# A change to a kernel

A Trainium2 kernel in raw Bass. Each change is traced through the code before it is run; then its result is given, and at the end why.

## The inputs

From the reference program:

~~~python
D_MODEL = 1024
BATCH = 1
SEQ = 512
DEPTH = 2
CHUNK = 64
N_EVEN = (DEPTH + 1) // 2
N_ODD = DEPTH // 2
EPS = 1e-6
POOL_WIDTH = D_MODEL // 2
POOL_WINDOWS = (2, 4, 8, 16)
POOL_N_GROUPS = len(POOL_WINDOWS)
POOL_GROUP = POOL_WIDTH // POOL_N_GROUPS
ATT_HEAD_DIM = 64
ATT_HEADS = (D_MODEL // 2) // ATT_HEAD_DIM
ATT_WIDTH = ATT_HEADS * ATT_HEAD_DIM
ATT_PREV_CHUNKS = 8
REL_CLIP = 256
MIX_IN = POOL_WIDTH + 3 * ATT_WIDTH
MIX_OUT = POOL_WIDTH + ATT_WIDTH
SSM_EXPAND = 2
SSM_D_INNER = SSM_EXPAND * D_MODEL
SSM_HEAD_DIM = 64
SSM_HEADS = SSM_D_INNER // SSM_HEAD_DIM
SSM_GROUPS = 8
SSM_HEADS_PER_GROUP = SSM_HEADS // SSM_GROUPS
SSM_D_STATE = 128
SSM_D_CONV = 4
SSM_CONV_DIM = SSM_D_INNER + 2 * SSM_GROUPS * SSM_D_STATE
SSM_IN = SSM_D_INNER + SSM_CONV_DIM + SSM_HEADS
DT_MIN = 0.001
DT_MAX = 0.1
MOE_GROUPS = 4
MOE_EXPERTS_PER_GROUP = 8
MOE_EXPERTS = MOE_GROUPS * MOE_EXPERTS_PER_GROUP
MOE_TOP_K = 2
MOE_D_FF = D_MODEL // 8
CTX_LEN = 256
GRID_W = 64
def setup_inputs(seed=0):
    out = dict(first_inputs(seed))
    for name, value in second_inputs(seed + 1).items():
        if name != "x":
            out[name + "_2"] = value
    return out
def setup_inputs(seed=0):
    import zlib
    import numpy as np
    out = dict(_drawn_inputs(seed))
    spreads = {}
    factors = {'rel_bias': 3.024,
     'ssm_conv_b': 3.513,
     'moe_b_group': 4.255,
     'moe_b_expert': 4.02,
     'cf_conv_b_2': 8.0,
     'cf_ln_b_2': 8.0,
     'att_sink_2': 8.0}
    for name, (base, spread) in spreads.items():
        noise = np.random.default_rng([zlib.crc32(name.encode()), seed]).standard_normal(out[name].shape)
        drawn = base * np.exp(spread * noise) if base else spread * noise
        out[name] = jnp.asarray(drawn.astype(out[name].dtype))
    for name, factor in factors.items():
        out[name] = (out[name] * factor).astype(out[name].dtype)
    return out
~~~

## The kernel

This version passes the check below. Parts that the changes do not touch are left out, as marked.

~~~python
from contextlib import ExitStack, contextmanager
import concourse.bass as bass
from concourse import mybir
F32 = mybir.dt.float32
ALU = mybir.AluOpType
ACT = mybir.ActivationFunctionType
AX = mybir.AxisListType.X
P = 128
S = 512
L = 256
D = 1024
KD = D // P
# ... lines 13 to 24 left out
EW = 3 * KD * P
HELD = 6
DEEP = 3
# ... lines 28 to 58 left out
class Count:
    def __init__(self, eng, key, sems, old, new):
        self.eng, self.key, self.sems, self.old, self.new = eng, key, sems, old, new
# ... lines 62 to 65 left out
    def step(self, name=None):
        return self._bump(self.key, 1, name)
# ... lines 68 to 70 left out
        at = (key, self.loop_name, book[key])
# ... lines 72 to 77 left out
    def _value(self, at, lag=0):
# ... lines 79 to 85 left out
    def at(self, name, lag=0):
        return self._value(self.old[name], lag) if self.old else 1
    def own(self):
        return self._value(self.last)
    def doer(self, name):
        return self.sems(self.old[name][0] if self.old else self.key)
# ... lines 92 to 105 left out
        self.lane, self.n, self.l, self.parts, self.cut = lane, 0, 0, [], None
# ... lines 107 to 126 left out
        self.cut = self.n
# ... lines 128 to 134 left out
def program(nc, a, out, upto, old, new):
    ctx = ExitStack()
    with ctx:
# ... lines 138 to 158 left out
        AW = 29344
        arena = sb("arena", [P, AW])
        MODW = AW - 1024
# ... lines 162 to 173 left out
        tensor_done, scalar_done, vector_done, gpsimd_done = (
            sems("tensor_done"), sems("scalar_done"), sems("vector_done"), sems("gpsimd_done"))
# ... lines 176 to 194 left out
        def C(name, lo=0, n=None):
            o, w = CONST[name]
            return const[:, o + lo:o + (w if n is None else lo + n)]
        col_at = {}
        def col(name, j=0, n=1, rows=P):
            o, w = col_at[name]
            assert j + n <= w
            return cols[0:rows, o + j:o + j + n]
        _o = 0
        for _n, _w in (("zero", 1), ("one", 1), ("warm", 1), ("eps", 1), ("eps2", 1), ("mod", 96), ("mod2", 96), ("A", 8), ("A2", 8),
                       ("Dh", 16), ("nwh", 16), ("dtb", 1), ("negA", 1), ("lgf", 4), ("lgb", 4), ("lgfb", 4),
                       ("lgbb", 4), ("hb", 4), ("gate", 8), ("gate2", 8), ("epsg", 1), ("lng", 16), ("lnt", 16), ("stat", 64),
# ... lines 207 to 210 left out
        class Arena:
            def __init__(self, at=0, end=AW):
                self.at, self.end = at, end
            def take(self, *shape):
                n = 1
                for s in shape:
                    n *= s
                v = arena[:, self.at:self.at + n]
                self.at += n
                assert self.at <= self.end, (self.at, self.end)
                if len(shape) == 2:
                    v = v.rearrange("p (a b) -> p a b", b=shape[1])
                if len(shape) == 3:
                    v = v.rearrange("p (a b c) -> p a b c", b=shape[1], c=shape[2])
                return v
        def bank(name):
            return psum[:, old.get(("bank", name), 0), :]
# ... lines 228 to 237 left out
            return res[:, D * t:D * (t + 1)]
        def stage_on(n):
            return upto >= n
        m0 = Arena()
        vraw = m0.take(VT, P)
        xraw = m0.take(4, D)
        mA = Arena(end=MODW)
        aT = mA.take(8, S)
        qk = mA.take(8, S)
# ... lines 247 to 255 stand in the diff
        T_inA = mH.take(3, 4, S // 2)
        inA_sums = [mH.take(12, P) for _ in range(2)]
        mE = Arena()
        rows = mE.take(DEEP, D)
        y_rows = mE.take(DEEP, D)
        at_T = mE.at
        rowsT = mE.take(2, 8, P)
        h_tok = arena[:, 0:4 * D].rearrange("p (a b) -> p a b", b=D)
        y_tok = [h_tok, arena[:, 4 * D:8 * D].rearrange("p (a b) -> p a b", b=D)]
# ... lines 265 to 269 left out
        mW = Arena(at=at_T, end=at_e)
# ... lines 271 to 273 left out
        mW = Arena(at=at_e, end=mE.at)
# ... lines 275 to 296 left out
        held_at = MODW - 5 * EW
        assert mE.at <= held_at
        in_thirds = lambda t: [t[:, 0:D], t[:, D:2 * D], t[:, 2 * D:3 * D]]
        held = [in_thirds(arena[:, held_at + EW * i:held_at + EW * (i + 1)]) for i in (3, 4, 0, 1)]
        held.append([ring[:, i].rearrange("p k n -> p (k n)") for i in (RING2, RING2 + 1)]
                    + [square.rearrange("p a n -> p (a n)")[:, 0:D]])
        held.append([hT[:, 2 * i:2 * i + 2, 0:S] for i in range(3)])
        assert routed_at + EW <= held_at
# ... lines 305 to 485 left out
        def jobname(*x):
            return ("job",) + x
# ... lines 488 to 511 left out
        def _(eng):
# ... lines 513 to 516 left out
            def job(*name):
                name = jobname(*name)
                if pe.loop_name is None:
                    if st["kept"] and name[1] == "quad":
                        b = BANKS - 1
                    else:
                        if st["kept"] and st["j"] % BANKS == BANKS - 1:
                            st["j"] += 1
                        b = st["j"] % BANKS
                        st["j"] += 1
                    if b in held:
                        eng.wait_ge(pe.doer(("free",) + held[b]), pe.at(("free",) + held[b]))
                else:
                    l = st["l"]
                    b = (st["j"] + l) % BANKS
                    st["l"] += 1
                    if b in st["in"]:
                        eng.wait_ge(pe.doer(("free",) + st["in"][b]), pe.at(("free",) + st["in"][b]))
                    else:
                        last = old.get(("lastjobs", pe.loop_name), {})
                        if b in last:
                            eng.wait_ge(pe.doer(("free",) + last[b]), pe.at(("free",) + last[b], lag=1))
                    st["in"][b] = name
                held[b] = name
                new[("bank", name)] = b
                return psum[:, b, :], ("full",) + name
            def take(name=None):
                slot, use, _, _ = slots.next()
                if name is not None:
                    new[("slot", name)] = slot
                    new[("use", name)] = use
                eng.wait_ge(weights_landed[slot], pe.at(("landed",) + use))
                return ring[:, slot], ("freed",) + use
# ... lines 550 to 668 left out
                nc.tensor.transpose(b[:, 0:P], vraw[:, t, :], C("ident")).then_inc(tensor_done, pe.step(full))
# ... lines 670 to 673 left out
                    mm = nc.tensor.transpose(b[:, t * P:(t + 1) * P], xraw[:, t, k * P:(k + 1) * P], C("ident"))
# ... lines 675 to 685 left out
            def moe(l):
# ... lines 687 to 697 left out
                            mm = nc.tensor.transpose(b[:, j * P:(j + 1) * P], hT[:, 4 * half + j, t * P:(t + 1) * P], C("ident"))
# ... lines 699 to 705 left out
                    mm = nc.tensor.transpose(b[:, 36 * t:36 * t + 36], logitT[0:36, t * P:(t + 1) * P], C("ident")[0:36, 0:36])
# ... lines 707 to 719 left out
                    mm = nc.tensor.transpose(b[0:32, t * P:(t + 1) * P], r4[:, t, 0:32], C("ident"))
# ... lines 721 to 729 left out
                    mm = nc.tensor.transpose(b[:, 32 * t:32 * t + 32], slot_of[0:32, t * P:(t + 1) * P], C("ident")[0:32, 0:32])
# ... lines 731 to 748 left out
                def rows_T(i):
                    eng.wait_ge(rows_landed[i % DEEP], pe.at(("rows", l, i)))
# ... lines 751 to 754 left out
                            mm = nc.tensor.transpose(b[:, j * P:(j + 1) * P], rows[:, i % DEEP, k * P:(k + 1) * P], C("ident"))
# ... lines 756 to 771 left out
                def hid_T(i):
                    b, full = job("hidT", l, i)
                    eng.wait_ge(vector_done, pe.at(("hid", l, i)))
                    nc.tensor.transpose(b[:, 0:P], hid[:, i % 2, :], C("ident")).then_inc(tensor_done, pe.step(full))
# ... lines 776 to 799 left out
                        mm = nc.tensor.transpose(b[:, t * P:(t + 1) * P], y_tok[0][:, t, k * P:(k + 1) * P], C("ident"))
# ... lines 801 to 835 left out
            def half_product(bank_, lhs, rhs, start, name):
                for k in range(4):
                    mm = nc.tensor.matmul(bank_[:, 0:S // 2], lhs[:, k, :], rhs(k), start=(start and k == 0), stop=(k == 3),
                                          skip_group_check=True)
# ... lines 840 to 884 left out
            for c in range(2):
                linear(("inA", c), lambda k: hT[:, k, :], ready="n1_0" if c == 0 else None)
# ... lines 887 to 896 left out
            for k in range(KD):
                if k == 4:
                    quad_turn(2)
                b, full = job("cT", k)
                for t in range(2):
                    mm = nc.tensor.transpose(b[:, t * P:(t + 1) * P], craw[:, t, k * P:(k + 1) * P], C("ident"))
                mm.then_inc(tensor_done, pe.step(full))
            for c in range(4):
                eng.wait_ge(scalar_done, pe.at(("vA", c)))
                b, full = job("vtA", c)
# ... lines 907 to 951 stand in the diff
                linear(("outA", c), lambda k: aT[:, k, :])
                if c == 6:
                    quad_turn(3)
            if stage_on(2):
                quad_part(QUAD_MOE[0], 0)
                norm_sum("n2_0")
                moe(0)
            if stage_on(3):
# ... lines 960 to 970 left out
                for q in range(2):
                    for t in range(4):
                        mm = nc.tensor.transpose(b[:, 64 * t + 32 * q:64 * t + 32 * q + 32],
                                                 dtT[0:32, q, t * P:(t + 1) * P], C("ident")[0:32, 0:32])
# ... lines 975 to 980 left out
                def ssm_scores(g):
                    for cc in range(2):
                        eng.wait_ge(vector_done, pe.at(("ssm_in", g, f"x{cc}")))
                        b, full = job("xtok", g, cc)
                        for t in range(4):
                            mm = nc.tensor.transpose(b[:, t * P:(t + 1) * P], g_x[:, g % 2, cc, t * P:(t + 1) * P], C("ident"))
                        mm.then_inc(tensor_done, pe.step(full))
                    eng.wait_ge(vector_done, pe.at(("ssm_in", g, "B")))
                    eng.wait_ge(vector_done, pe.at(("ssm_in", g, "C")))
# ... lines 990 to 1140 left out
                                mm = nc.tensor.transpose(b[:, hh * P:(hh + 1) * P], pr2[pr_no(l, r)][:, hh, i * P:(i + 1) * P], C("ident"))
# ... lines 1142 to 1252 left out
                        mm = nc.tensor.transpose(b[:, k * P:(k + 1) * P], xT[:, 4 * hh + k, t * P:(t + 1) * P], C("ident"))
                    mm.then_inc(tensor_done, pe.step(full))
        @block.sync
        def _(eng):
# ... lines 1257 to 1282 left out
            def expert_put(l, *some):
                for e in some:
# ... lines 1285 to 1288 left out
                            eng.wait_ge(tensor_done, sp.at(("full",) + (jobname("ssm", 7, "z1", "x") if l else jobname("cT", KD - 1))))
                    elif e == 2:
                        eng.wait_ge(tensor_done, sp.at(("full",) + jobname("out" + "AM"[l], 0, "x")))
                    elif e == 4:
                        eng.wait_ge(tensor_done, sp.at(("full",) + jobname("quad", QUAD_MOE[l])))
                    elif e == 5:
                        eng.wait_ge(tensor_done, sp.at(("full",) + jobname("h_tok", l, 3, 1)))
                    w = a[f"moe_w_{l}"][e]
                    to = held[e % HELD]
                    if e % HELD < 4:
                        i = (3, 4, 0, 1)[e % HELD]
                        eng.dma_start(arena[:, held_at + EW * i:held_at + EW * (i + 1)], w).then_inc(expert_landed[e % HELD], sp.landing(f"expert_{e % HELD}", ("expert", l, e)))
# ... lines 1301 to 1378 left out
        def _(eng):
            ac = Count(eng, "scalar_done", sems, old, new)
            def act(out_, in_, f, bias=0.0, scale=1.0, **kw):
                if bias == 0.0 and f != ACT.Copy:
                    bias = col("zero", rows=out_.shape[0]) if out_.start_partition() == 0 else bias0(out_)
                return nc.scalar.activation(out_, in_, f, bias=bias, scale=scale, **kw)
# ... lines 1385 to 1388 left out
            def copy(out_, in_):
                return nc.scalar.activation(out_, in_, ACT.Copy)
            def evac(job_, out_, n=S, rows=None, name=None):
                j = jobname(*job_)
                eng.wait_ge(ac.doer(("full",) + j), ac.at(("full",) + j))
                b = bank(j)
                src = b[:, 0:n] if rows is None else b[rows[0]:rows[1], 0:n]
                copy(out_, src).then_inc(scalar_done, ac.step([("free",) + j] + ([name] if name else [])))
            def tanh_half(job_, out_, n=S, name=None):
                j = jobname(*job_)
                eng.wait_ge(tensor_done, ac.at(("full",) + j))
                act(out_, bank(j)[:, 0:n], ACT.Tanh, scale=0.5).then_inc(scalar_done, ac.step(name))
            def squares(name, src, wait, n=KD, ctxs=None, first=0):
                for k in range(first, first + n):
                    wait(k)
                    prev = sq_state["hist"]
                    if len(prev) >= 2:
                        eng.wait_ge(ac.doer(("sq_used",) + prev[-2]), ac.at(("sq_used",) + prev[-2]))
                    if n == 1 and prev:
                        eng.wait_ge(ac.doer(("sq_used",) + prev[-1]), ac.at(("sq_used",) + prev[-1]))
# ... lines 1409 to 1419 left out
            def inv_root(name, div, eps, x=True, c=False):
# ... lines 1421 to 1424 left out
                for tag, o, n in parts:
                    j = jobname("ss", name, tag)
                    eng.wait_ge(tensor_done, ac.at(("full",) + j))
                    act(rstd[:, o:o + n], bank(j)[:, 0:n], ACT.Ln, bias=eps, scale=1.0 / div).then_inc(scalar_done, ac.step(("free",) + j))
                eng.wait_ge(scalar_done, ac.own())
                for tag, o, n in parts:
                    act(rstd[:, o:o + n], rstd[:, o:o + n], ACT.Exp, scale=-0.5).then_inc(scalar_done, ac.step(("rstd", name, tag)))
# ... lines 1432 to 1434 left out
            eng.dma_start(col("dtb", rows=32), a["ssm_dt_bias"].rearrange("o h -> h o")).then_inc(dtb_landed, ac.landing("dtb", "dtb"))
            eng.dma_start(col("negA", rows=32), a["ssm_A_log"].rearrange("o h -> h o")).then_inc(A_log_landed, ac.landing("A_log", "A_log"))
            def bias_load(h):
                if h >= 2:
                    eng.wait_ge(vector_done, ac.at(("biasA_used", h - 2)))
                else:
                    eng.wait_ge(vector_done, ac.at("bias_mask"))
                for lo, n in ((0, S - 64), (64, S)):
                    eng.dma_start(bias_s[lo:lo + 64, h % 2, 0:n], a["rel_tiles"][h, lo:lo + 64, 0:n]).then_inc(bias_landed[h % 2], ac.landing(f"bias_{h % 2}", ("biasA", h)))
# ... lines 1444 to 1448 left out
            for t in range(VT):
                evac(("vec", t), vec[:, t * P:(t + 1) * P], n=P, name=("vec", t))
            eng.wait_ge(scalar_done, ac.own())
            for v, nm in enumerate(("c", "c_2", "c_ctx_2")):
                act(col("ctmp", 8 * v, 8), V(nm, 0, 8), ACT.Tanh, scale=0.5).then_inc(scalar_done, ac.step(("tanh_c", v)))
            for k in range(KD):
                evac(("xT", k), xT[:, k, :], name=("xT", k))
            eng.wait_ge(scalar_done, ac.own())
            def quad_out(q):
                if q:
                    eng.wait_ge(tensor_done, ac.at(("full",) + jobname("turn", QUAD_ORDER[QUAD_ORDER.index(q) - 1])))
                evac(("quad", q), quad_rows, name=("quad_rows", q))
# ... lines 1461 to 1465 left out
            def part_copy(g, n, i):
                prev = pair_before(g, n)
                if prev:
                    eng.wait_ge(vector_done, ac.at((("C11", "C12", "C22")[i - 1], "ssm") + prev))
                eng.wait_ge(tensor_done, ac.at((("Q1", "Q6", "Q5")[i - 1], g, n)))
                b = bank(jobname("ssm_z", g, n) if i == 3 else pair_jobs(g, n)[1])
                copy(part_ssm[:, i - 1, :], b[:, 0:S // 2]).then_inc(scalar_done, ac.step((f"copy_{i}", "ssm", g, n)))
            def in_out(i):
                c, c4 = IN_A[i], IN_A[i] % 4
# ... lines 1475 to 1480 stand in the diff
                    evac(("inA", i, "x"), aT[:, 4 + c4, :], name=("vA", c4))
            in_out(0)
            in_out(1)
            for p in range(1, 8):
                part_copy("A", p, 1)
                part_copy("A", p, 3)
                part_copy("A", p, 2)
                in_out(2 * p)
                if p in (3, 7):
                    quad_out(QUAD_INA[p][0])
                in_out(2 * p + 1)
            for k in range(KD):
                evac(("cT", k), cT[:, k, :], n=L, name=("cT", k))
            for c in range(4):
                j = jobname("vtA", c)
# ... lines 1496 to 1522 stand in the diff
                inv_root("n2_0", D, col("eps"))
            def moe(l):
                for t in range(4):
                    for half in range(2):
                        evac(("h_tok", l, t, half), h_tok[:, t, half * S:(half + 1) * S])
                    if t == 0:
                        quad_out(QUAD_MOE[l])
                    eng.wait_ge(scalar_done, ac.own())
                    eng.dma_start(h_dram[l][t * P:(t + 1) * P, :], h_tok[:, t, :]).then_inc(h_rows_stored, 16)
                eng.wait_ge(vector_done, ac.at(("top2", l)))
                act(r1[:, :, 0:4], r1[:, :, 0:4], ACT.Exp).then_inc(scalar_done, ac.step(("eg", l)))
                act(rs_[:, 4, :], rs_[:, 4, :], ACT.Exp).then_inc(scalar_done, ac.step(("er", l)))
                if l:
                    for i, (n, c) in enumerate(CTX_FIRST):
                        evac((n, 0, c, "c"), ctx_kept[:, L * i:L * i + L], n=L, name=("ctx_kept", i))
                    eng.wait_ge(scalar_done, ac.own())
                    eng.dma_start(ctx_dram, ctx_kept).then_inc(ctx_stored, 16)
                def rows_copy(i):
                    for half in range(2):
                        j = jobname("rowsT", l, i, half)
                        eng.wait_ge(tensor_done, ac.at(("full",) + j))
                        copy(rowsT[:, i % 2, 4 * half:4 * half + 4, :].rearrange("p k n -> p (k n)"), bank(j)).then_inc(scalar_done, ac.step([("free",) + j, ("rowsT", l, i)]))
# ... lines 1545 to 1547 left out
                for i in range(STEPS):
                    if i + 1 < STEPS:
                        tanh_half(("up", l, i + 1), e_t[:, (i + 1) % 2, :], n=P, name=("e_t", l, i + 1))
                    evac(("hidT", l, i), hidT[:, i % 2, :], n=P, name=("hidT", l, i))
# ... lines 1552 to 1557 left out
                if l:
                    for n, c in CTX_LAST[0:3]:
                        evac((n, 0, c, "c"), q_[:, c, S:S + L], n=L, name=("q_ctx", c))
            if stage_on(2):
                moe(0)
            if stage_on(3):
# ... lines 1564 to 1566 left out
                act(col("negA", rows=32), col("negA", rows=32), ACT.Exp).then_inc(scalar_done, ac.step("expA_log"))
# ... lines 1568 to 1570 left out
                act(dtT[0:32, 1, :], dtT[0:32, 1, :], ACT.Exp, scale=-1.0).then_inc(scalar_done, ac.step())
                eng.wait_ge(scalar_done, ac.own())
                act(dtT[0:32, 1, :], dtT[0:32, 1, :], ACT.Ln, bias=col("one", rows=32)).then_inc(scalar_done, ac.step("dt_ln"))
# ... lines 1574 to 1582 left out
                def conv_tanh(g, n):
# ... lines 1584 to 1586 left out
                    act(g_t[silus[0] % 2], halves(ssm_dst(g, n)), ACT.Tanh, scale=0.5).then_inc(scalar_done, ac.step(("conv_t", g, n)))
                    silus[0] += 1
                def z_gate(g, zz):
# ... lines 1590 to 1592 left out
                    eng.wait_ge(ac.doer(("full",) + j), ac.at(("full",) + j))
                    act(g_z[zz], halves(bank(j)), ACT.Tanh, scale=0.5).then_inc(scalar_done, ac.step(("zt", g, zz)))
                def seg_exp(h):
                    eng.wait_ge(vector_done, ac.at(("arg", h)))
                    act(g_seg[:, h % 4, :], g_seg[:, h % 4, :], ACT.Exp).then_inc(scalar_done, ac.step(("seg_e", h)))
# ... lines 1598 to 1606 left out
                for g in range(8):
                    for t in range(3):
                        j = jobname("cb", g, t)
                        eng.wait_ge(tensor_done, ac.at(("full",) + j))
                        if g >= 1:
                            eng.wait_ge(vector_done, ac.at(("seg", 4 * g - 1)))
                        act(g_cb[:, SOFF[t] + P:SOFF[t] + S - t * P], bank(j)[:, P:S - t * P], ACT.Identity, scale=0.25).then_inc(scalar_done, ac.step([("cb_e", g, t)]))
# ... lines 1614 to 1640 left out
            if stage_on(4):
# ... lines 1642 to 1647 left out
                eng.wait_ge(tensor_done, ac.at(("full",) + j))
                act(rstd[:, S:S + L], bank(j)[:, 0:L], ACT.Ln, bias=col("eps"), scale=1.0 / D).then_inc(scalar_done, ac.step(("free",) + j))
                eng.wait_ge(scalar_done, ac.own())
                act(rstd[:, S:S + L], rstd[:, S:S + L], ACT.Exp, scale=-0.5).then_inc(scalar_done, ac.step(("rstd", ("b2", 0), "c")))
# ... lines 1652 to 1654 left out
            if stage_on(5):
# ... lines 1656 to 1660 left out
                eng.wait_ge(tensor_done, ac.at(("full",) + j))
                act(rstd[:, 0:S], bank(j), ACT.Ln, bias=col("eps2"), scale=1.0 / D).then_inc(scalar_done, ac.step(("free",) + j))
                j = jobname("ss", "fin1", "x")
                eng.wait_ge(tensor_done, ac.at(("full",) + j))
                act(square[:, 1, 0:S], bank(j), ACT.Ln, bias=col("eps"), scale=1.0 / D).then_inc(scalar_done, ac.step(("free",) + j))
                eng.wait_ge(scalar_done, ac.own())
                act(rstd[:, 0:S], rstd[:, 0:S], ACT.Exp, scale=-0.5).then_inc(scalar_done, ac.step(("rstd", ("b2", 0), "x")))
                act(square[:, 1, 0:S], square[:, 1, 0:S], ACT.Exp, scale=-0.5).then_inc(scalar_done, ac.step("fin1_root"))
            if stage_on(6):
# ... lines 1670 to 1673 left out
                act(col("lgt", 0, 16), col("lgt", 0, 16), ACT.Exp, scale=-1.0).then_inc(scalar_done, ac.step())
                eng.wait_ge(scalar_done, ac.own())
                act(col("lgt", 0, 16), col("lgt", 0, 16), ACT.Ln, bias=col("one")).then_inc(scalar_done, ac.step("lgt"))
                zn = {"n": 0}
                def z_tanh_halves(z, order):
# ... lines 1679 to 1682 left out
                    for tag in order:
                        j = jobname(*z, tag)
                        eng.wait_ge(ac.doer(("full",) + j), ac.at(("full",) + j))
                        act(halved(zt(n), int(tag), nb), flat(bank(j), nb), ACT.Tanh, scale=0.5).then_inc(scalar_done, ac.step(("zt", n, tag)))
                def copies(a, b, beside=None):
# ... lines 1688 to 1693 left out
                    copy(part_sum[:, 0, 0:w], x[:, 0:w]).then_inc(scalar_done, ac.step(("copy_1", a)))
# ... lines 1695 to 1699 left out
                    copy(part_sum[:, 1, 0:w], x[:, 0:w]).then_inc(scalar_done, ac.step(("copy_2", a)))
                    eng.wait_ge(tensor_done, ac.at(("P5", a)))
                    eng.wait_ge(vector_done, ac.at(("C11", a)))
                    copy(part_sum[:, 0, 0:w], z[:, 0:w]).then_inc(scalar_done, ac.step(("copy_3", a)))
                def evac_half(b):
# ... lines 1705 to 1707 left out
                    eng.wait_ge(tensor_done, ac.at(("full",) + j))
                    copy(halved(dst, 0, nb), flat(bank(j), nb)).then_inc(scalar_done, ac.step([("free",) + j, name + ("0",)]))
                for l in range(2 if upto > 6 else 1):
# ... lines 1711 to 1720 left out
                            eng.wait_ge(tensor_done, ac.at(("full",) + j))
# ... lines 1722 to 1738 left out
                    def att_exp(r, n, j):
# ... lines 1740 to 1742 left out
                        for hh in range(4):
                            w = P * len(key_tiles(n)) + L
                            pr = pr2[q][:, hh, 0:w]
                            act(pr, pr, ACT.Exp, bias=col("stat", 16 * q + 4 + hh),
                                accum_out=col("stat", 16 * q + 8 + hh)).then_inc(scalar_done, ac.step(("exp2", l, n, 4 * j + hh)))
# ... lines 1748 to 1751 left out
                            eng.wait_ge(tensor_done, ac.at(("full",) + j))
# ... lines 1753 to 1757 left out
                        eng.wait_ge(tensor_done, ac.at(("full",) + jn))
# ... lines 1759 to 1768 left out
                            eng.wait_ge(tensor_done, ac.at(("full",) + jobname("av", l, rounds[r - 2][0])))
# ... lines 1770 to 1773 left out
                            eng.wait_ge(tensor_done, ac.at(("full",) + jn))
# ... lines 1775 to 1788 left out
                    def ret_decay(h):
# ... lines 1790 to 1795 left out
                        for b_ in range(2):
                            act(rctx[:, b_, :], to_end, ACT.Exp, scale=col("lg", lf),
                                bias=col("lgm", lf) if b_ else col("zero")).then_inc(scalar_done, ac.step())
                            act(rtmp[:, b_, :], to_start, ACT.Exp, scale=col("lg", lb),
                                bias=col("lgp", lb) if b_ else col("zero")).then_inc(scalar_done, ac.step(("rtmp", l, h)))
# ... lines 1801 to 1886 left out
        def _(eng):
            ve = Count(eng, "vector_done", sems, old, new)
            v = nc.vector
            def ts(out_, in0, s1, s2=None, op0=ALU.mult, op1=None):
                if op1 is None:
                    return v.tensor_scalar(out_, in0, s1, None, op0)
                return v.tensor_scalar(out_, in0, s1, s2, op0, op1)
            def tt(out_, in0, in1, op):
                return v.tensor_tensor(out_, in0, in1, op)
            def stt(out_, in0, s, in1, op0=ALU.mult, op1=ALU.mult):
                return v.scalar_tensor_tensor(out_, in0, s, in1, op0, op1)
            def red(out_, in_, op, negate=False):
                return v.tensor_reduce(out_, in_, AX, op, negate=negate)
            def full(*name):
                j = jobname(*name)
                eng.wait_ge(ve.doer(("full",) + j), ve.at(("full",) + j))
                return bank(j), ("free",) + j
# ... lines 1904 to 1926 left out
            def combine(a, b, mid=None, late=None):
# ... lines 1928 to 1935 left out
                tt(to, flat(bank(ja0), nb), flat(part_sum[:, 0, :], nb), ALU.add).then_inc(vector_done, ve.step(
# ... lines 1937 to 1945 left out
                tt(to, flat(bank(jb0), nb), flat(part_sum[:, 0, :], nb), ALU.add).then_inc(vector_done, ve.step(
# ... lines 1947 to 1951 left out
                tt(to, flat(bank(ja1), nb), flat(part_sum[:, 1, :], nb), ALU.add).then_inc(vector_done, ve.step(
# ... lines 1953 to 1968 left out
            def modulated(name, w, scale, shift, src, ctx_part=None):
                eng.wait_ge(vector_done, ve.own())
                stt(col("A", 0, 8), scale, 1.0, w, ALU.add, ALU.mult).then_inc(vector_done, ve.step())
# ... lines 1972 to 1975 left out
                for k in range(KD + 1):
                    if k < KD:
                        stt(hT[:, k, 0:S], src(k), col("A", k), rstd[:, 0:S]).then_inc(vector_done, ve.step([("hs", name, k)] + ([] if ctx_part else [("rstd_used", name)])))
                    if k >= 1:
                        eng.wait_ge(vector_done, ve.at(("hs", name, k - 1)))
                        ts(hT[:, k - 1, 0:S], hT[:, k - 1, 0:S], shift(k - 1), op0=ALU.add).then_inc(vector_done, ve.step(("h", name, k - 1)))
                if ctx_part:
                    modulated_ctx(name, ctx_part[1])
            def modulated_ctx(name, shift):
                eng.wait_ge(scalar_done, ve.at(("rstd", name, "c")))
                for k in range(KD + 1):
                    if k < KD:
                        stt(hT[:, k, S:S + L], cT[:, k, :], col("A2", k), rstd[:, S:S + L]).then_inc(vector_done, ve.step([("hcs", name, k), ("rstd_used", name)]))
                    if k >= 1:
                        eng.wait_ge(vector_done, ve.at(("hcs", name, k - 1)))
                        ts(hT[:, k - 1, S:S + L], hT[:, k - 1, S:S + L], shift(k - 1), op0=ALU.add).then_inc(vector_done, ve.step(("hc", name, k - 1)))
            v.memset(ones[:, :], 1.0).then_inc(vector_done, ve.step("ones"))
            v.memset(bias_s[0:64, :, S - 64:S], -1e30).then_inc(vector_done, ve.step("bias_mask"))
# ... lines 1994 to 1998 left out
            for i, nm in enumerate(("c", "c_2", "c_ctx_2")):
                eng.wait_ge(scalar_done, ve.at(("tanh_c", i)))
                ts(col("ctmp", 8 * i, 8), col("ctmp", 8 * i, 8), 0.5, 0.5, ALU.mult, ALU.add).then_inc(vector_done, ve.step())
# ... lines 2002 to 2004 left out
            ts(col("Dh", 0, 16), V("ssm_D", 0, 16), 0.5).then_inc(vector_done, ve.step())
            ts(col("nwh", 0, 16), V("ssm_norm_w", 0, 16), 0.5).then_inc(vector_done, ve.step())
            eng.wait_ge(tensor_done, ve.at(("full",) + jobname("xT", KD - 1)))
# ... lines 2008 to 2026 left out
            def c12(g, n):
# ... lines 2028 to 2031 left out
                tt(bank(jw)[:, S // 2:S], bank(jz)[:, 0:S // 2], part_ssm[:, 1, :], ALU.add).then_inc(vector_done, ve.step(
                    [("C12", "ssm", g, n), ("full",) + jw, ("free",) + jz]))
            def c22(g, n):
                x = bank(pair_jobs(g, n)[1])
# ... lines 2036 to 2040 left out
            eng.wait_ge(tensor_done, ve.at(("full",) + jobname("inA", 1, "x")))
# ... lines 2042 to 2044 left out
            def pooling(g):
# ... lines 2046 to 2057 left out
                ic = C("inv_count", 16 * g, 16)
# ... lines 2059 to 2067 left out
                c11("A", i)
                if i >= 4:
                    pooling(i - 4)
                c12("A", i)
                c22("A", i)
                if i in (4, 7):
                    quad_add(1 if i == 4 else 2)
            def pool_out():
                for g in range(4):
# ... lines 2077 to 2106 stand in the diff
                    return
                w = S + L if SUMMED[name] else S
                eng.wait_ge(scalar_done, ve.at(("sq", name, k)))
                eng.wait_ge(vector_done, ve.own())
                if k == 1:
                    tt(rstd[:, 0:w], square[:, 0, 0:w], square[:, 1, 0:w], ALU.add).then_inc(vector_done, ve.step([("sq_used", name, 0), ("sq_used", name, 1)]))
                else:
                    tt(rstd[:, 0:w], rstd[:, 0:w], square[:, k % 2, 0:w], ALU.add).then_inc(vector_done, ve.step([("sq_used", name, k)] + ([("sq_sum", name)] if k == KD - 1 else [])))
            def residual(jobs, gate, name, norm):
# ... lines 2116 to 2123 left out
            def route(l):
                b, free = full("route", l)
                eng.wait_ge(rb_landed, ve.at(("rb", l)))
                ts(logitT[0:36, :], b[0:36, :], rb[0:36, :], op0=ALU.add).then_inc(vector_done, ve.step([free, ("biased", l)]))
# ... lines 2128 to 2132 left out
                red(m, G, ALU.max).then_inc(vector_done, ve.step())
# ... lines 2134 to 2137 left out
                ts(r1[:, :, 4:8], r1[:, :, 0:4], 0.0, op0=ALU.is_equal).then_inc(vector_done, ve.step())
                eng.wait_ge(vector_done, ve.own())
                tt(r1[:, :, 4:8], r1[:, :, 4:8], C("rank", 0, 4).unsqueeze(1).broadcast_to([P, 4, 4]), ALU.mult).then_inc(vector_done, ve.step(("grp", l)))
                eng.wait_ge(vector_done, ve.own())
                red(rs_[:, 1, :], r1[:, :, 4:8], ALU.max).then_inc(vector_done, ve.step())
# ... lines 2143 to 2151 left out
                for t in range(4):
                    red(r3[:, t, 0:8], r2[:, t, 0:32].rearrange("p (g e) -> p e g", g=4), ALU.add).then_inc(vector_done, ve.step())
                eng.wait_ge(vector_done, ve.own())
                sel = r3[:, :, 0:8]
                def first_max(vals, mx, tmp, hot, name=None):
                    red(mx, vals, ALU.max).then_inc(vector_done, ve.step())
# ... lines 2158 to 2160 left out
                    tt(tmp, tmp, C("rank", 0, 8).unsqueeze(1).broadcast_to([P, 4, 8]), ALU.mult).then_inc(vector_done, ve.step())
                    eng.wait_ge(vector_done, ve.own())
                    red(rs_[:, 11, :], tmp, ALU.max).then_inc(vector_done, ve.step())
# ... lines 2164 to 2167 left out
                stt(r3[:, :, 24:32], r3[:, :, 16:24], -3e38, sel, ALU.mult, ALU.add).then_inc(vector_done, ve.step())
# ... lines 2169 to 2186 left out
                ts(over[0:32, :], pos[0:32, :], float(LANES), op0=ALU.is_gt).then_inc(vector_done, ve.step())
                eng.wait_ge(vector_done, ve.own())
                red(e_col[0:32, 1:2], e_col[0:32, 4:11], ALU.add).then_inc(vector_done, ve.step(("need", l)))
# ... lines 2190 to 2195 left out
                ts(e_col[0:32, 3:4], e_col[0:32, 3:4], float(LANES), R("spare_slot", 32), ALU.mult, ALU.add).then_inc(vector_done, ve.step())
# ... lines 2197 to 2199 left out
                ts(slot_of[0:32, :], over[0:32, :], R("first_slot", 32), op0=ALU.add).then_inc(vector_done, ve.step(("slot_of", l)))
                ts(spare_t[0:32, 0, :], R("block_no", 32), e_col[0:32, 2:3], op0=ALU.is_ge).then_inc(vector_done, ve.step(("ended", l)))
# ... lines 2202 to 2205 left out
                for c in range(2):
                    red(place[:, 0, 4 * c:4 * c + 4], pick[:, c, :].rearrange("p (t e) -> p t e", t=4), ALU.add).then_inc(vector_done, ve.step())
# ... lines 2208 to 2211 left out
                red(place[:, 1, :], passed[:, :, :], ALU.add).then_inc(vector_done, ve.step())
                tt(in_one[:, :, :], passed[:, :, 0:STEPS], passed[:, :, 1:STEPS + 1], ALU.subtract).then_inc(vector_done, ve.step())
                eng.wait_ge(vector_done, ve.own())
                ts(place[:, 2, :], place[:, 1, :], -float(P), float(P), ALU.mult, ALU.add).then_inc(vector_done, ve.step())
# ... lines 2216 to 2223 left out
                ts(block_t[:, 1, :], b[:, 0:STEPS], float(NO_PAIR), op0=ALU.add).then_inc(vector_done, ve.step(free))
                eng.wait_ge(vector_done, ve.own())
                ts(block_t[:, 2, :], block_t[:, 1, :], float(S), -float(S), ALU.is_ge, ALU.mult).then_inc(vector_done, ve.step())
# ... lines 2227 to 2232 left out
                ts(spare_t[:, 1, :], b[:, 0:2 * SPARE], float(P), R("row_no"), ALU.mult, ALU.add).then_inc(vector_done, ve.step(free))
# ... lines 2234 to 2236 left out
                red(rs_[:, 5, :], r1[:, :, 0:4], ALU.add).then_inc(vector_done, ve.step())
                eng.wait_ge(scalar_done, ve.at(("er", l)))
                ts(rs_[:, 6, :], rs_[:, 4, :], 1.0, op0=ALU.add).then_inc(vector_done, ve.step())
# ... lines 2240 to 2242 left out
                v.reciprocal(rs_[:, 8, :], rs_[:, 7, :]).then_inc(vector_done, ve.step())
# ... lines 2244 to 2248 left out
                ts(w_slot, b[:, 0:STEPS], 0.5).then_inc(vector_done, ve.step([free, ("w_slot", l)]))
# ... lines 2250 to 2312 left out
                            eng.wait_ge(tensor_done, ve.at(("full",) + jobname("cb", g - 1, 3)))
# ... lines 2314 to 2403 left out
                        eng.wait_ge(tensor_done, ve.at(("full",) + jobname("ssm", 0, "z1", "x")))
# ... lines 2405 to 2490 left out
            if stage_on(6):
# ... lines 2492 to 2515 left out
                for l in range(2 if upto > 6 else 1):
# ... lines 2517 to 2570 left out
                    def att_max(r, n, j):
                        q = pr_no(l, r)
                        pr = pr2[q]
# ... lines 2574 to 2576 left out
                            eng.wait_ge(tensor_done, ve.at(("full",) + jobname("pt2", l, *rounds[r - 3], 4)))
# ... lines 2578 to 2596 left out
                    def att_norm(r, n, j):
                        q = pr_no(l, r)
                        w = P * len(key_tiles(n)) + L
                        for h0 in (0, 2):
# ... lines 2601 to 2605 left out
                            for hh in (h0, h0 + 1):
                                pr = pr2[q][:, hh, 0:w]
# ... lines 2608 to 2634 left out
                            eng.wait_ge(tensor_done, ve.at(("full",) + jobname("pt2", l, n, j, 4)))
# ... lines 2636 to 2639 left out
                    eng.wait_ge(tensor_done, ve.at(("full",) + jobname("att_z", l, *z_parts(l, len(rounds) - 2)[0])))
# ... lines 2641 to 2643 left out
                    eng.wait_ge(tensor_done, ve.at(("full",) + jobname("av", l, rounds[-1][0])))
# ... lines 2645 to 2850 left out
        def _(eng):
            po = Count(eng, "gpsimd_done", sems, old, new)
# ... lines 2853 to 2866 left out
                        eng.wait_ge(tensor_done, po.at(("full",) + jobname("h_tok", l, 3, 1)))
# ... lines 2868 to 2873 left out
                        eng.wait_ge(tensor_done, po.at(("full",) + jobname("quad", QUAD_MOE[l])))
# ... lines 2875 to 2965 left out
def layout(inputs):
# ... lines 2967 to 2969 left out
    rows = []
# ... lines 2971 to 2975 left out
        elif n in ("cf_conv_w_2a", "cf_conv_w_2b"):
# ... lines 2977 to 3001 left out
    for _ in range(2):
# ... lines 3003 to 3011 left out
~~~

## The check

Each version is built for the chip and then run in the instruction-level simulator with its race detector on. The run must end, and the outputs must be finite and agree with the reference within bounds. A version can fail by a data race, a semaphore race, a deadlock, NaN or inf, wrong values, a read of memory that it has not written, or a refusal by the build. The simulator fills memory that was never written with NaN and refuses most reads of bytes that still belong to an earlier tile.

## Change 1, to the kernel above

~~~diff
--- before.py
+++ after.py
@@ -247,9 +247,12 @@
         vTok = mA.take(4, S)
         bias_s = mA.take(2, S)
         prob = [[mA.take(P * (t + 1)) for t in range(4)] for _ in range(2)]
-        probT = mA.take(4, S)
+        probT = [mA.take(4, S)]
         pool_w = mA.take(4, P)
         up = mA.take(4, S + 16)
+        probT.append(arena[:, mA.at - 4 * (S + 16):mA.at - 4 * (S + 16) + 4 * S].rearrange("p (a n) -> p a n", a=4))
+        m2 = Arena(at=mA.at, end=MODW - 2 * EW)
+        prob += [[m2.take(P * (t + 1)) for t in range(4)] for _ in range(2)]
         win_at = mA.at - 4 * (S + 16) - 4 * P - 4 * S
         win = [arena[:, win_at + (S + 16) * i:win_at + (S + 16) * (i + 1)] for i in range(2)]
         mH = Arena(at=mA.at, end=MODW - 2 * D)
@@ -907,45 +910,50 @@
                 for t in range(4):
                     mm = nc.tensor.transpose(b[:, t * P:(t + 1) * P], aT[:, 4 + c, t * P:(t + 1) * P], C("ident"))
                 mm.then_inc(tensor_done, pe.step(full))
-            def scoresA(h):
-                po, c = 64 * (h % 2), h // 2
-                eng.wait_ge(scalar_done, pe.at(("qkA", c)))
-                eng.wait_ge(scalar_done, pe.at(("qkA", 4 + c)))
+            def scoresA(p):
+                eng.wait_ge(scalar_done, pe.at(("qkA", p)))
+                eng.wait_ge(scalar_done, pe.at(("qkA", 4 + p)))
                 for t in range(4):
-                    b, full = job("scA", h, t)
                     n = P * (t + 1)
-                    nc.tensor.matmul(b[:, 0:n], qk[po:po + 64, c, t * P:(t + 1) * P],
-                                            qk[po:po + 64, 4 + c, 0:n], start=True, stop=True).then_inc(tensor_done, pe.step(full))
+                    for hh in range(2):
+                        b, full = job("scA", 2 * p + hh, t)
+                        nc.tensor.matmul(b[:, 0:n], qk[64 * hh:64 * hh + 64, p, t * P:(t + 1) * P],
+                                         qk[64 * hh:64 * hh + 64, 4 + p, 0:n], start=True, stop=True).then_inc(tensor_done, pe.step(full))
             for g in range(4):
                 eng.wait_ge(vector_done, pe.at(("pooled", g)))
                 eng.wait_ge(pool_w_landed, pe.at("pool_w"))
                 b, full = job("poolA", g)
                 nc.tensor.matmul(b, pool_w[:, g, :], up[:, g, 0:S], start=True, stop=True).then_inc(tensor_done, pe.step(full))
             scoresA(0)
-            for h in range(8):
-                if h + 1 < 8:
-                    scoresA(h + 1)
-                for t in range(4):
-                    eng.wait_ge(vector_done, pe.at(("probA", h, t)))
-                    b, full = job("ptA", h, t)
-                    for q in range(t + 1):
-                        mm = nc.tensor.transpose(b[:, q * P:(q + 1) * P], prob[h % 2][t][:, q * P:(q + 1) * P],
-                                                 C("ident"))
-                    mm.then_inc(tensor_done, pe.step(full))
+            for p in range(4):
+                if p < 3:
+                    scoresA(p + 1)
+                for h in (2 * p, 2 * p + 1):
+                    for t in range(4):
+                        eng.wait_ge(vector_done, pe.at(("probA", h, t)))
+                        b, full = job("ptA", h, t)
+                        for q in range(t + 1):
+                            mm = nc.tensor.transpose(b[:, q * P:(q + 1) * P], prob[h % 4][t][:, q * P:(q + 1) * P],
+                                                     C("ident"))
+                        mm.then_inc(tensor_done, pe.step(full))
+                b, full = job("oA", p)
                 for t in range(4):
                     eng.wait_ge(scalar_done, pe.at(("vtokA", t)))
-                    eng.wait_ge(scalar_done, pe.at(("ptcA", h, t)))
-                b, full = job("oA", h)
-                po = 64 * (h % 2)
-                for t in range(4):
-                    mm = nc.tensor.matmul(b[po:po + 64, t * P:S], vTok[:, t, 64 * h:64 * h + 64],
-                                          probT[:, t, t * P:S], start=(t == 0), stop=(t == 3),
-                                          skip_group_check=True)
+                    for h in (2 * p, 2 * p + 1):
+                        if t == 0:
+                            for u in range(3):
+                                eng.wait_ge(scalar_done, pe.at(("ptcA", h, u)))
+                            eng.wait_ge(vector_done, pe.at(("ptcA", h, 3)))
+                    for hh in range(2):
+                        h = 2 * p + hh
+                        mm = nc.tensor.matmul(b[64 * hh:64 * hh + 64, t * P:S], vTok[:, t, 64 * h:64 * h + 64],
+                                              probT[hh][:, t, t * P:S], start=(t == 0), stop=(t == 3),
+                                              skip_group_check=True)
                 mm.then_inc(tensor_done, pe.step(full))
             for k in range(4):
                 eng.wait_ge(vector_done, pe.at(("aoutA", k)))
-            for h in range(8):
-                eng.wait_ge(scalar_done, pe.at(("oA_c", h)))
+            for p in range(4):
+                eng.wait_ge(scalar_done, pe.at(("oA_c", p)))
             for c in range(8):
                 if c % 2 == 0:
                     quad_part(3, c // 2)
@@ -1475,6 +1483,10 @@
                 if c < 4:
                     eng.wait_ge(vector_done, ac.at("up_zero"))
                     evac(("inA", i, "x"), up[:, c4, 16:16 + S], name=("uA", c4))
+                elif c < 8:
+                    j = jobname("inA", i, "x")
+                    eng.wait_ge(ac.doer(("full",) + j), ac.at(("full",) + j))
+                    act(qk[:, c - 4, :], bank(j), ACT.Copy, scale=0.125).then_inc(scalar_done, ac.step([("free",) + j, ("qkA", c - 4)]))
                 elif c < 12:
                     evac(("inA", i, "x"), qk[:, c - 4, :], name=("qkA", c - 4))
                 else:
@@ -1496,27 +1508,33 @@
                 eng.wait_ge(tensor_done, ac.at(("full",) + j))
                 copy(vTok[:, :, c * P:(c + 1) * P], bank(j).rearrange("p (t n) -> p t n", t=4)).then_inc(scalar_done, ac.step([("free",) + j] + [("vtokA", c)]))
             def soft(h):
+                eng.wait_ge(vector_done, ac.at(("smA", h)))
                 for t in range(4):
-                    eng.wait_ge(vector_done, ac.at(("smA", h, t)))
-                    n = P * (t + 1)
-                    pr = prob[h % 2][t][:, 0:n]
-                    act(pr, pr, ACT.Exp, bias=col("stat", 8 * (h % 2) + t),
-                        accum_out=col("stat", 16 + 8 * (h % 2) + t)).then_inc(scalar_done, ac.step(("expA", h, t)))
+                    pr = prob[h % 4][t][:, 0:P * (t + 1)]
+                    act(pr, pr, ACT.Exp, bias=col("stat", 16 + 4 * (h % 4) + t),
+                        accum_out=col("stat", 32 + 4 * (h % 4) + t)).then_inc(scalar_done, ac.step(("expA", h, t)))
                 if h + 2 < 8:
                     bias_load(h + 2)
-            soft(0)
-            for h in range(8):
-                for t in range(4):
+            def turned(h):
+                for t in range(3):
                     j = jobname("ptA", h, t)
                     eng.wait_ge(tensor_done, ac.at(("full",) + j))
-                    if h >= 1:
-                        eng.wait_ge(tensor_done, ac.at(("full",) + jobname("oA", h - 1)))
-                    copy(probT[:, 0:t + 1, t * P:(t + 1) * P],
+                    if h >= 2:
+                        eng.wait_ge(tensor_done, ac.at(("full",) + jobname("oA", h // 2 - 1)))
+                    copy(probT[h % 2][:, 0:t + 1, t * P:(t + 1) * P],
                          bank(j)[:, 0:P * (t + 1)].rearrange("p (q n) -> p q n", n=P)).then_inc(scalar_done, ac.step([("free",) + j, ("ptcA", h, t)]))
-                if h + 1 < 8:
-                    soft(h + 1)
-                po = 64 * (h % 2)
-                evac(("oA", h), aT[po:po + 64, 4 + h // 2, :], rows=(po, po + 64), name=("oA_c", h))
+            soft(0)
+            soft(1)
+            for p in range(4):
+                if p < 3:
+                    soft(2 * p + 2)
+                if p:
+                    evac(("oA", p - 1), aT[:, 3 + p, :], name=("oA_c", p - 1))
+                turned(2 * p)
+                if p < 3:
+                    soft(2 * p + 3)
+                turned(2 * p + 1)
+            evac(("oA", 3), aT[:, 7, :], name=("oA_c", 3))
             if stage_on(2):
                 router_load(0)
                 squares("n2_0", lambda k: xT[:, k, :], lambda k: (quad_out(3) if k == 6 else None, eng.wait_ge(vector_done, ac.at(("xA", k)))))
@@ -2077,30 +2095,44 @@
                     b, free = full("poolA", g)
                     ts(aT[:, g, :], b, V("pool_scale", g)).then_inc(vector_done, ve.step([free, ("aoutA", g)]))
             def smA(h):
+                q = h % 4
                 eng.wait_ge(bias_landed[h % 2], ve.at(("biasA", h)))
                 for t in range(4):
                     b, free = full("scA", h, t)
                     n = P * (t + 1)
-                    if h >= 2:
-                        eng.wait_ge(tensor_done, ve.at(("full",) + jobname("ptA", h - 2, t)))
-                    stt(prob[h % 2][t][:, 0:n], b[:, 0:n], 0.125, bias_s[:, h % 2, 3 * P - t * P:S], ALU.mult, ALU.add).then_inc(vector_done, ve.step([free, ("biasA_used", h)]))
+                    if h >= 4:
+                        eng.wait_ge(tensor_done, ve.at(("full",) + jobname("ptA", h - 4, t)))
+                    v.tensor_tensor_reduce(prob[q][t][:, 0:n], b[:, 0:n], bias_s[:, h % 2, 3 * P - t * P:S], 1.0, -3e38,
+                                           ALU.add, ALU.max, col("stat", 4 * q + t)).then_inc(vector_done, ve.step([free, ("biasA_used", h)]))
+                eng.wait_ge(vector_done, ve.own())
+                ts(col("stat", 16 + 4 * q, 4), col("stat", 4 * q, 4), -1.0).then_inc(vector_done, ve.step(("smA", h)))
+            def nrA(h):
+                q = h % 4
+                eng.wait_ge(scalar_done, ve.at(("expA", h, 3)))
+                v.reciprocal(col("stat", 48 + 4 * q, 4), col("stat", 32 + 4 * q, 4)).then_inc(vector_done, ve.step())
                 eng.wait_ge(vector_done, ve.own())
                 for t in range(4):
-                    red(col("stat", 8 * (h % 2) + t), prob[h % 2][t][:, 0:P * (t + 1)], ALU.max, negate=True).then_inc(vector_done, ve.step(("smA", h, t)))
-            def nrA(h):
-                for t in range(4):
-                    eng.wait_ge(scalar_done, ve.at(("expA", h, t)))
-                    v.reciprocal(col("stat", 32 + t), col("stat", 16 + 8 * (h % 2) + t)).then_inc(vector_done, ve.step())
-                eng.wait_ge(vector_done, ve.own())
-                for t in range(4):
-                    pr = prob[h % 2][t][:, 0:P * (t + 1)]
-                    ts(pr, pr, col("stat", 32 + t)).then_inc(vector_done, ve.step(("probA", h, t)))
+                    pr = prob[q][t][:, 0:P * (t + 1)]
+                    ts(pr, pr, col("stat", 48 + 4 * q + t)).then_inc(vector_done, ve.step(("probA", h, t)))
+            def last_turned(h):
+                b, free = full("ptA", h, 3)
+                if h >= 2:
+                    eng.wait_ge(tensor_done, ve.at(("full",) + jobname("oA", h // 2 - 1)))
+                v.tensor_copy(probT[h % 2][:, :, 3 * P:4 * P], b.rearrange("p (q n) -> p q n", n=P)).then_inc(vector_done, ve.step([free, ("ptcA", h, 3)]))
             pool_out()
             smA(0)
-            for h in range(8):
-                nrA(h)
-                if h + 1 < 8:
-                    smA(h + 1)
+            smA(1)
+            for p in range(4):
+                if p < 3:
+                    smA(2 * p + 2)
+                if p:
+                    last_turned(2 * p - 1)
+                nrA(2 * p)
+                if p < 3:
+                    smA(2 * p + 3)
+                last_turned(2 * p)
+                nrA(2 * p + 1)
+            last_turned(7)
             eng.wait_ge(vector_done, ve.own())
             def sum_square(name, k):
                 if k < 1:
~~~

### Trace

1. The hunks, in order.
   - Hunk 1, arena: `probT` becomes a list of two. The second aliases `up`. `m2` adds `prob[2]` and `prob[3]` from `mA.at`, with end `MODW - 2 * EW`.
   - Hunk 2, tensor queue: scores are made per head pair, jobs `scA`. Transposes `ptA` read `prob[h % 4]`. One `oA` job per pair reads both `probT` buffers and waits for `ptcA` on `scalar_done` (u = 0..2) and on `vector_done` (3).
   - Hunk 3, scalar: chunks 4..7 of inA are copied to `qk` with scale 0.125.
   - Hunk 4, scalar: `soft` waits once per head. `turned` copies three `ptA` tiles. `oA` is evacuated per pair into `aT[:, 3 + p]`.
   - Hunk 5, vector: `smA` uses `tensor_tensor_reduce` and a negation, `nrA` takes one reciprocal, and `last_turned` copies tile 3. The order of these calls is new. `stat` columns 0..63 are used.

2. Space. `mA` starts at 0: `aT` 4096, `qk` to 8192, `vTok` to 10240, `bias_s` to 11264, `prob` to 13824 (2 × 1280), `probT[0]` to 15872, `pool_w` to 16384, `up` to 18496. `m2` runs from 18496 to 21056. Its end is 28320 − 6144 = 22176, so the assert in `take` holds. `probT[1]` is 16384..18432, inside `up`. `win_at` is 18496 − 2112 − 512 − 2048 = 13824, still the start of `probT[0]`.

3. Do the new aliases clash with old users? `up` is last read by the four `poolA` matmuls, which precede every `ptA` on the tensor queue. `turned(1)` waits for `("full",) + jobname("ptA", 1, t)`, and matmuls complete in program order as the Trainium skill's TensorE page states, so that closes it. `mH` shares 18496 onwards, with `T_inA` at 18496..21568. `smA(2)` waits for `scA` of head 2, issued after all the inA products, so products that read `T_inA` have finished. Held expert slots 3 and 4 start at 12960 + 9216 = 22176, above `m2`. Slot 1 (16032..19104) overlaps both `probT[1]` and `prob[2]`. Its two earliest candidates are gated by the printed `e == 2` wait on `outA` 0, which the tensor queue reaches after all of attention.

4. Hunk 3: the 0.125 factor moves from the old `stt` to the query copy. `scA` then carries the scale once, and `smA` adds only the bias. The values are equivalent.

5. `stat` indices: maxima at 4q+t (0..15), negated at 16.., sums at 32.., reciprocals at 48..63. The column table gives `("stat", 64)`, so the highest use, 48 + 12 + 3 = 63, fits. `ts` of the maxima follows `eng.wait_ge(vector_done, ve.own())`, and `soft` waits for `("smA", h)`, which that `ts` sets. `tensor_tensor_reduce` takes one PSUM tensor and one SBUF tensor, which is within the one-PSUM-input rule. The Trainium skill does not describe that builder's argument order, so nothing is closed about the call itself.

6. `oA(p)` in PSUM: head 2p writes partitions 0..63 and head 2p+1 writes 64..127 of one bank, each with `start=(t == 0)`. The Trainium skill's PSUM page makes the cleared zero region the bank × the quadrants written, so the start on quadrants 2, 3 leaves the bits of quadrants 0, 1 alone. The single increment sits on the last matmul, and earlier ones complete before it. This is sound.

7. Queue orders, first trips.
   - Tensor: `poolA` 0..3, `scoresA(0)` (heads 0, 1), then p = 0: `scoresA(1)` (heads 2, 3), `ptA` of head 0, `ptA` of head 1, `oA(0)`; then p = 1: `scoresA(2)` (heads 4, 5), `ptA` of heads 2 and 3, `oA(1)`.
   - Vector: `smA(0)`, `smA(1)`; p = 0: `smA(2)`, `nrA(0)`, `smA(3)`, `last_turned(0)`, `nrA(1)`; p = 1: `smA(4)`, `last_turned(1)`, `nrA(2)`, `smA(5)`, `last_turned(2)`, `nrA(3)`.
   - Scalar: `soft(0)`, `soft(1)`; p = 0: `soft(2)`, `turned(0)`, `soft(3)`, `turned(1)`; p = 1: `soft(4)`, evacuation of `oA(0)`, `turned(2)`, and so on.

8. Does the trip p = 0 flow? `smA(2)` needs scores of head 2, issued in tensor p = 0, and bias 2, loaded at the end of `soft(0)`. `nrA(0)` needs `expA(0, 3)` from `soft(0)`. `smA(3)` needs head 3 scores and bias 3, loaded after `soft(1)`. `last_turned(0)` needs `ptA(0, 3)`, which needs `probA(0, 3)` from `nrA(0)`. `nrA(1)` then allows `ptA` of head 1. Bank waits, taken as a rotation of about seven or eight banks, ask only for frees of scores of heads 0..3 and of early `ptA` tiles, all of which these calls or `turned(0)` provide. p = 0 proceeds up to `oA(0)`.

9. Can `oA(0)` start? On the tensor queue, at t = 0, for h = 0 and h = 1: `eng.wait_ge(vector_done, pe.at(("ptcA", h, 3)))`. The only line that records `("ptcA", h, 3)` is the step in `last_turned(h)`, since `turned` covers `range(3)`. For h = 1 the call is `last_turned(2 * p - 1)` under `if p:`, in vector trip p = 1, placed after `smA(2 * p + 2)`, that is after `smA(4)`.

10. Can `smA(4)` finish before `oA(0)`? It runs `full("scA", 4, t)`, which waits with `eng.wait_ge(ve.doer(("full",) + j), ve.at(("full",) + j))`. The `scA` job of head 4 is issued only by `scoresA(2)`, which is `scoresA(p + 1)` at tensor p = 1. That stands after the whole body of p = 0, `oA(0)` included. So:
    - tensor sits at `oA(0)` waiting for `ptcA(1, 3)` from vector;
    - vector sits in `smA(4)` waiting for `scA(4, 0)` from tensor;
    - the producer of each wait is behind the other queue's wait.
    Both waits block their in-order instruction streams. The vector count that `oA(0)` asks for includes the step of `last_turned(1)`, later than all four of `smA(4)`'s steps and its negation, so no earlier increment can satisfy it. Likewise the tensor count for `scA(4, 0)` is above the count of `oA(0)`.

11. Might another queue break the cycle? Scalar in p = 1 is at `soft(4)`, whose first line waits for `("smA", 4)` from vector, so it is stuck too. No gpsimd or sync work supplies either name. Slot counts and bank numbers do not enter: the two named waits suffice. The same shape repeats for p = 1 (`oA(1)` needs `last_turned(3)`, behind `smA(6)`, which needs `scoresA(3)`), while p = 3 has no following score, so only the early trips close the loop.

12. Weighing. The arena aliases, PSUM halves and `stat` columns hold. The call to `tensor_tensor_reduce` leaves a small possibility of a refusal by the build. The cycle between `oA(0)`, `smA(4)`, `scoresA(2)` and `last_turned(1)` is certain on every schedule. The forecast is a deadlock in the attention of the first layer, with tensor, vector and scalar all waiting.

Verdict before the run: it deadlocks (chance of passing: 3 in 100).

### Result

The version deadlocked.

~~~text
DeadlockException: Deadlock detected!
simulate(): machine quiescent with 45 timeline(s) still parked — deadlock:
  core 0 I-11904: parked on SemWait { wait: SyncWait { sync_type: semaphore, id: 100, ant_name: Some("tensor_done"), wait_mode: sem_ge_imm, wait_value: Some(173), wait_reg: None }, receive_overhead_ns: 0 }
  core 0 I-13143: parked on SemWait { wait: SyncWait { sync_type: semaphore, id: 102, ant_name: Some("vector_done"), wait_mode: sem_ge_imm, wait_value: Some(131), wait_reg: None }, receive_overhead_ns: 8 }
  core 0 I-17071: parked on SemWait { wait: SyncWait { sync_type: semaphore, id: 100, ant_name: Some("tensor_done"), wait_mode: sem_ge_imm, wait_value: Some(130), wait_reg: None }, receive_overhead_ns: 11 }
  core 0 I-24452: parked on SemWait { wait: SyncWait { sync_type: semaphore, id: 123, ant_name: Some("h_rows_stored"), wait_mode: sem_ge_imm, wait_value: Some(64), wait_reg: None }, receive_overhead_ns: 8 }
  core 0 I-776: parked on SemWait { wait: SyncWait { sync_type: semaphore, id: 102, ant_name: Some("vector_done"), wait_mode: sem_ge_imm, wait_value: Some(132), wait_reg: None }, receive_overhead_ns: 29 }
[cut]
~~~

## Trying a fix

Steps 9 to 11 found it. `vector_done` 132 fits `last_turned(1)`, awaited by `oA(0)`; 131 fits `("smA", 4)`, awaited by `soft(4)`; and `tensor_done` 130 fits `scA(4, 0)`. The repair puts `last_turned` first, and likewise the `oA` evacuation before `soft(2 * p + 2)`.

~~~diff
--- before.py
+++ after.py
@@ -1527,8 +1527,8 @@
             soft(1)
             for p in range(4):
+                if p:
+                    evac(("oA", p - 1), aT[:, 3 + p, :], name=("oA_c", p - 1))
                 if p < 3:
                     soft(2 * p + 2)
-                if p:
-                    evac(("oA", p - 1), aT[:, 3 + p, :], name=("oA_c", p - 1))
                 turned(2 * p)
                 if p < 3:
@@ -2124,8 +2124,8 @@
             smA(1)
             for p in range(4):
+                if p:
+                    last_turned(2 * p - 1)
                 if p < 3:
                     smA(2 * p + 2)
-                if p:
-                    last_turned(2 * p - 1)
                 nrA(2 * p)
                 if p < 3:
~~~

`last_turned(1)` needs only `ptA(1, 3)`, so `oA(0)` can run and `scoresA(2)` follows. If the rotation has seven banks, `scA(4, 3)` reuses the bank of `oA(0)`; evacuating before `soft(4)` keeps that wait out of a second cycle. With seven or eight banks the later trips also flow. What remains is a race over the new aliases at left-out lines, or wrong values from `tensor_tensor_reduce`; both look unlikely. Chance of passing: 84 in 100.

The patched version passed the check.

The run confirms that the patched version ends with accepted outputs in the simulator; it was not run on a chip. The patch cures the cycle. It gives up running `smA(2 * p + 2)` and `soft(2 * p + 2)` ahead of the previous pair's last copy and evacuation. The hunk that moves the `oA` evacuation, the first in the diff, rests on the left-out bank count, and neither hunk was tested alone. Issuing `oA(p)` after the next `scoresA` is another place, but also depends on that count.

## Why change 1 failed

The deciding rule comes from the code: each wait's only producer sits behind the other queue's wait. Before the change, scalar copied all four `ptA` tiles of a head before `soft(h + 1)`, and tensor issued `scoresA(h + 1)` before the products of head h, so no copy stood behind later scores. The Trainium skill's page on hangs lists unsatisfiable semaphore waits as a cause, so a chip would hang too (not run).

The trace in hindsight. Steps 9 and 10 decided it, and both hold. The patched version keeps the `tensor_tensor_reduce` call, the `m2` space and the aliases, so step 12's doubt about a build refusal is settled, and the check accepts the overlaps of step 3. Step 8 guessed the bank count ("seven or eight banks"), whose definition is left out; step 3's expert order rests partly on left-out lines.

To carry over. When a change moves a copy to another engine in a software-pipelined loop, write each queue's calls for two trips and check that the copy does not stand behind a wait for work its consumer's queue issues only afterwards.
